# A change to a kernel

A Trainium2 kernel in Tile. Each change is traced through the code before it is run; then its result is given, and at the end why.

## The inputs

From the reference program:

~~~python
D_MODEL = 1024
BATCH = 1
SEQ = 512
DEPTH = 1
MIX_WIDTH = D_MODEL
MOBA_WIDTH = MIX_WIDTH // 2
MOBA_HEAD_DIM = 64
MOBA_HEADS = MOBA_WIDTH // MOBA_HEAD_DIM
MOBA_BLOCK = 256
MOBA_TOPK = 3
QUERY_CHUNK = 128
GDN_WIDTH = MIX_WIDTH - MOBA_WIDTH
GDN_HEAD_DIM = 128
GDN_HEADS = GDN_WIDTH // GDN_HEAD_DIM
GDN_CONV = 4
GDN_CHUNK = 64
IN_SPLITS = (MOBA_WIDTH,) * 4 + (GDN_WIDTH,) * 4 + (GDN_HEADS, GDN_HEADS)
IN_WIDTH = sum(IN_SPLITS)
RMS_EPS = 1e-6
NEG_INF = -1e30
CHUNK = 64
EPS = 1e-6
LRU_WIDTH = D_MODEL
LRU_HEADS = 8
LRU_HEAD_DIM = LRU_WIDTH // LRU_HEADS
LRU_CONV = 4
LRU_C = 8.0
CONV_WIDTH = D_MODEL
CONV_GROUPS = 8
CONV_K = 3
N_BRANCHES = 2
IN_COLS = 2 * LRU_WIDTH + 3 * CONV_WIDTH + N_BRANCHES * D_MODEL
PEER_HEADS = 8
PEER_NKEYS = 128
PEER_N = PEER_NKEYS * PEER_NKEYS
PEER_DKEY = 256
PEER_HALF = PEER_DKEY // 2
PEER_TOPK = 16
PEER_BLOCK = 128
_drawn_inputs = setup_inputs
def setup_inputs(seed=0):
    out = dict(first_inputs(seed))
    for name, value in second_inputs(seed + 1).items():
        if name != "x":
            out[name + "_2"] = value
    return out
def setup_inputs(seed=0):
    import zlib
    import numpy as np
    out = dict(_drawn_inputs(seed))
    spreads = {}
    factors = {'norm1_g_2': 2.831,
     'conv_a_b_2': 15.427,
     'b_a_2': 64.0,
     'b_x_2': 64.0,
     'norm2_g_2': 26.392,
     'final_g_2': 8.077}
    for name, (base, spread) in spreads.items():
        noise = np.random.default_rng([zlib.crc32(name.encode()), seed]).standard_normal(out[name].shape)
        drawn = base * np.exp(spread * noise) if base else spread * noise
        out[name] = __import__('jax').numpy.asarray(drawn.astype(out[name].dtype))
    for name, factor in factors.items():
        out[name] = (out[name] * factor).astype(out[name].dtype)
    return out
~~~

## The kernel

This version passes the check below. Parts that the changes do not touch are left out, as marked.

~~~python
from contextlib import ExitStack
import numpy as np
import concourse.bass as bass
import concourse.tile as tile
from concourse import mybir
F32 = mybir.dt.float32
F32R = mybir.dt.float32r
I32 = mybir.dt.int32
BF16 = mybir.dt.bfloat16
U32 = mybir.dt.uint32
AF = mybir.ActivationFunctionType
OP = mybir.AluOpType
AX = mybir.AxisListType
PSUM = bass.MemoryType.PSUM
T = 512
KD = 8
NEG = -1.0e30
DIST_MASK = 1.0e32
C_ID, C_U, C_M = 0, 128, 256
LEVELS = [1, 2, 4, 8, 16, 32, 64]
C_DIST = C_M + 128 * len(LEVELS)
C_IOTA = C_DIST + 512
C_W = C_IOTA + 128
def make_const():
# ... lines 25 to 28 left out
    for n, b in enumerate(LEVELS):
        blk = (p[:, None] // (2 * b)) == (p[None, :] // (2 * b))
# ... lines 31 to 37 left out
VEC = {}
# ... lines 39 to 41 left out
    VEC[_n] = (_off, _w)
    _off += _w
VEC_W = _off
# ... lines 45 to 85 left out
class K:
    pass
def first_loads(g, xr):
    nc = g.nc
    g.w0 = wblock_load(g, g.a["w1"][0])
    for k in range(KD):
        nc.sync.dma_start(xr[:, k, :], g.a["xT"][:, k, :])
    nc.sync.dma_start(g.cst, g.a["cst"])
def setup(g, tc, ctx, a):
    nc = tc.nc
    g.nc, g.tc, g.a = nc, tc, a
    g.const = ctx.enter_context(tc.tile_pool(name="const", bufs=1))
    g.wp = ctx.enter_context(tc.tile_pool(name="wp", bufs=WB))
    g.cst = g.const.tile([128, C_W], F32, name="cst")
    g.vec = g.const.tile([128, VEC_W], F32, name="vec")
    nc.sync.dma_start(g.vec, a["vec"])
    g.nhalf = g.const.tile([128, 64], F32, name="nhalf")
    nc.vector.memset(g.nhalf, -0.5)
    g.ones = g.const.tile([128, 1], F32, name="ones")
    nc.vector.memset(g.ones, 1.0)
    g.ident = g.cst[:, C_ID:C_ID + 128]
def vec(g, name, i, n=1):
    o, w = VEC[name]
    return g.vec[:, o + i:o + i + n]
def split(g, hi, lo, src, lo_eng=None):
    nc = g.nc
    nc.scalar.copy(hi, src)
    return (lo_eng or nc.vector).tensor_tensor(out=lo, in0=src, in1=hi.bitcast(F32), op=OP.subtract)
def wblock_load(g, src, k=KD, width=128):
    raw = g.wp.tile([128, k, width], F32, name="wraw", tag="wraw")
    g.nc.sync.dma_start(raw, src)
    return raw
def wblock(g, src, k=KD, width=128, lo_eng=None, ret=False, raw=None):
    nc = g.nc
    if raw is None:
        raw = wblock_load(g, src, k, width)
    hi = g.wp.tile([128, k, width], F32R, name="whi", tag="whi")
# ... lines 123 to 137 stand in the diff
    t = [pool.tile([128, n], F32, name=f"sp{i}") for i in range(4)]
    nc.scalar.activation(t[0], z, AF.Abs)
    nc.scalar.activation(t[1], t[0], AF.Exp, scale=-1.0)
    nc.vector.tensor_scalar(out=t[2], in0=t[1], scalar1=2.0, scalar2=None, op0=OP.add)
    nc.vector.reciprocal(t[2], t[2])
    nc.vector.tensor_tensor(out=t[1], in0=t[1], in1=t[2], op=OP.mult)
    nc.vector.tensor_tensor(out=t[2], in0=t[1], in1=t[1], op=OP.mult)
    nc.vector.tensor_scalar(out=t[3], in0=t[2], scalar1=1.0 / 17, scalar2=None, op0=OP.mult)
    for c in (15, 13, 11, 9, 7, 5, 3):
        nc.vector.scalar_tensor_tensor(t[3], t[3], 1.0 / c, t[2], op0=OP.add, op1=OP.mult)
    nc.vector.tensor_scalar(out=t[3], in0=t[3], scalar1=1.0, scalar2=None, op0=OP.add)
    nc.vector.scalar_tensor_tensor(t[3], t[3], 2.0, t[1], op0=OP.mult, op1=OP.mult)
    nc.vector.scalar_tensor_tensor(out, z, 0.0, t[3], op0=OP.max, op1=OP.add)
def scaled_split(g, hi, lo, x, name):
    nc = g.nc
    for k in range(KD):
        nc.scalar.activation(hi[:, k, :], x[:, k, :], AF.Copy, scale=vec(g, name, k))
        nc.vector.scalar_tensor_tensor(lo[:, k, :], x[:, k, :], vec(g, name, k), hi[:, k, :].bitcast(F32),
                                       op0=OP.mult, op1=OP.subtract)
def rms_sum(g, pool, src):
    nc = g.nc
    acc = pool.tile([128, T], F32, name="sacc", tag="cacc")
    for k in range(KD):
        if k == 0:
            nc.scalar.activation(acc, src(k), AF.Square)
        else:
            s = pool.tile([128, T], F32, name="ssq", tag="cth")
            nc.scalar.activation(s, src(k), AF.Square)
            nc.vector.tensor_tensor(out=acc, in0=acc, in1=s, op=OP.add)
    return acc
def rms_finish(g, pool, acc, rb, rtok, dim=1024, eps=1e-6):
    nc = g.nc
    st = g.pg.tile([128, 512], F32, name="st", tag="pg")
    for tt in range(4):
        nc.tensor.matmul(st[:, tt:tt + 1], acc[:, tt * 128:(tt + 1) * 128], g.ones, start=True, stop=True)
    ms = pool.tile([128, 4], F32, name="ms")
    nc.vector.tensor_scalar(out=ms, in0=st[:, :4], scalar1=1.0 / dim, scalar2=eps, op0=OP.mult, op1=OP.add)
    nc.gpsimd.tensor_tensor(out=rtok, in0=ms, in1=g.nhalf[:, :4], op=OP.pow)
    bc = g.pg.tile([128, 512], F32, name="bc", tag="pg")
    for tt in range(4):
        nc.tensor.transpose(bc[:, tt * 128:(tt + 1) * 128], rtok[:, tt:tt + 1].to_broadcast([128, 128]), g.ident)
# ... lines 179 to 219 stand in the diff
            return v
        def mm(o, l, r):
# ... lines 222 to 231 stand in the diff
            for t in (2, 1, 0):
# ... lines 233 to 280 stand in the diff
                for b in range(4):
                    mm(stp[:, qi * 4 + b:qi * 4 + b + 1], s2[:, b * 128:(b + 1) * 128], g.ones)
            rl2 = R.tile([128, 2, 4], F32, name="rl2")
            f2 = rl2.rearrange("p q b -> p (q b)")
            V.tensor_scalar(out=f2, in0=stp[:, :8], scalar1=1e-6, scalar2=None, op0=OP.add)
            nc.gpsimd.tensor_tensor(out=f2, in0=f2, in1=g.nhalf[:, :8], op=OP.pow)
            rk, rq = rl2[:, 0, :], rl2[:, 1, :]
            fv = R.tile([128, 4], F32, name="fv")
            fa = R.tile([128, 4], F32, name="fa")
            fk = R.tile([128, 4], F32, name="fk")
            fq = R.tile([128, 4], F32, name="fq")
            V.tensor_tensor(out=fv, in0=rk, in1=beta[:, :, h], op=OP.mult)
# ... lines 293 to 368 stand in the diff
                    V.tensor_copy(S2, pS[:, :128])
                else:
                    V.scalar_tensor_tensor(S2, S, el[:, b:b + 1], pS[:, :128], op0=OP.mult, op1=OP.add)
                S = S2
            so = R.tile([128, 4], F32, name="so")
            junk = R.tile([128, 128], F32, name="junk")
            for b in range(4):
                nc.scalar.activation(junk, po[:, b, :], AF.Square, scale=fq[:, b:b + 1], accum_out=so[:, b:b + 1])
            V.tensor_scalar(out=so, in0=so, scalar1=1.0 / 128, scalar2=1e-6, op0=OP.mult, op1=OP.add)
# ... lines 378 to 459 stand in the diff
    nc = g.nc
    V = nc.vector
    g.sp4 = g.const.tile([128, 8], F32, name="sp4")
    g.nsp4 = g.const.tile([128, 8], F32, name="nsp4")
    g.bh = g.const.tile([128, 16], F32, name="bh")
    with tc.tile_pool(name="lc", bufs=1) as P:
        o, w = VEC["lam"]
        nl = P.tile([128, 8], F32, name="nl")
        V.tensor_scalar(out=nl, in0=g.vec[:, o:o + 8], scalar1=-1.0, scalar2=None, op0=OP.mult)
        softplus(g, P, g.sp4, nl, 8)
    V.tensor_scalar(out=g.nsp4, in0=g.sp4, scalar1=-4.0, scalar2=None, op0=OP.mult)
    V.tensor_scalar(out=g.sp4, in0=g.sp4, scalar1=4.0, scalar2=None, op0=OP.mult)
    o, w = VEC["ba"]
    V.tensor_scalar(out=g.bh, in0=g.vec[:, o:o + 16], scalar1=0.5, scalar2=None, op0=OP.mult)
def block2(g, xr):
    nc, tc = g.nc, g.tc
    V = nc.vector
    with ExitStack() as ctx:
        P = ctx.enter_context(tc.tile_pool(name="b2", bufs=1, reuse_waits="tile"))
        R = ctx.enter_context(tc.tile_pool(name="b2r", bufs=2, reuse_waits="tile"))
        pb = g.pg
# ... lines 481 to 483 left out
        xhi = P.tile([128, 8, T], F32R, name="xhi")
        xlo = P.tile([128, 8, T], F32R, name="xlo")
        scaled_split(g, xhi, xlo, xr, "n1")
        rb = P.tile([128, T], F32, name="rb")
        rtok = P.tile([128, 4], F32, name="rtok")
        blk = [0]
        ahead = []
        def emit_tile():
            w = wblock(g, g.a["w2"][blk[0]])
            blk[0] += 1
            return proj_tile(g, w, xhi, xlo)
        def next_tile():
            return ahead.pop(0) if ahead else emit_tile()
        ssum = rms_sum(g, R, lambda k: xr[:, k, :])
        ahead += [emit_tile() for _ in range(2)]
        rms_finish(g, R, ssum, rb, rtok)
        mhi = P.tile([128, 8, T], F32R, name="mhi")
        mlo = P.tile([128, 8, T], F32R, name="mlo")
        def scaled(nm, out=None, half=False):
# ... lines 503 to 508 left out
        for i in range(8):
# ... lines 510 to 537 left out
            V.tensor_tensor_scan(hs, av, ti, 0.0, op0=OP.mult, op1=OP.add)
            ga = scaled("ga")
            g2 = t("g2")
            nc.scalar.activation(g2, ga, AF.Square)
            V.tensor_scalar(out=g2, in0=g2, scalar1=GC, scalar2=1.0, op0=OP.mult, op1=OP.add)
            nc.gpsimd.tensor_tensor(out=g2, in0=g2, in1=ga, op=OP.mult)
            nc.scalar.activation(g2, g2, AF.Tanh, scale=GS)
            V.scalar_tensor_tensor(g2, g2, 1.0, ga, op0=OP.add, op1=OP.mult)
# ... lines 546 to 550 left out
            nc.gpsimd.tensor_tensor(out=vb, in0=vb, in1=rb, op=OP.mult)
            V.tensor_tensor(out=cb[:, 2:2 + T], in0=next_tile(), in1=vb, op=OP.mult)
            bw = lambda k: vec(g, "cbw", i * 3 + k)
            yb = t("yb")
            nc.scalar.activation(yb, cb[:, 2:2 + T], AF.Copy, scale=bw(2))
            for k in (1, 0):
                V.scalar_tensor_tensor(yb, cb[:, k:k + T], bw(k), yb, op0=OP.mult, op1=OP.add)
            nc.gpsimd.tensor_tensor(out=yb, in0=yb, in1=bb, op=OP.mult)
            ma = scaled("ma", half=True)
            nc.scalar.activation(ma, ma, AF.Tanh)
            V.scalar_tensor_tensor(ma, ma, 1.0, hs, op0=OP.add, op1=OP.mult)
            mb = scaled("mb", half=True)
            nc.scalar.activation(mb, mb, AF.Tanh)
            V.scalar_tensor_tensor(mb, mb, 1.0, yb, op0=OP.add, op1=OP.mult)
            V.scalar_tensor_tensor(ma, ma, 0.5, mb, op0=OP.mult, op1=OP.add)
            nc.scalar.activation(mhi[:, i, :], ma, AF.Copy, scale=0.5)
            V.scalar_tensor_tensor(mlo[:, i, :], ma, 0.5, mhi[:, i, :].bitcast(F32), op0=OP.mult, op1=OP.subtract)
        for k in range(KD):
            ps = proj_tile(g, wblock(g, g.a["wo2"][k]), mhi, mlo)
            V.tensor_tensor(out=xr[:, k, :], in0=ps, in1=xr[:, k, :], op=OP.add)
GT = [0]
DT = [1, 2, 3]
ND = len(DT) * 128
TB = 32
NEXP = 128
START = [0]
for _a in range(8):
# ... lines 578 to 584 stand in the diff
    L = g.L
    pt = g.pg
    g.xtok = {tt: L.tile([128, 1024], F32, name=f"xtok{tt}") for tt in GT}
    g.xnt = {tt: L.tile([128, 1024], F32, name=f"xnt{tt}") for tt in GT}
    g.xhi = L.tile([128, 8, T], F32R, name="xhi")
    g.xlo = L.tile([128, 8, T], F32R, name="xlo")
    g.idxf = L.tile([128, 4, 128], F32, name="idxf")
    g.wgt = L.tile([128, 4, 128], F32, name="wgt")
    with ExitStack() as c2:
        P = c2.enter_context(tc.tile_pool(name="pq", bufs=1, reuse_waits="tile"))
        R = c2.enter_context(tc.tile_pool(name="pqr", bufs=2, reuse_waits="tile"))
        rank = P.tile([128, NCAND, 32], BF16, name="rank")
        nc.gpsimd.tensor_copy(rank, g.cst[:, C_IOTA:C_IOTA + NCAND, None].to_broadcast([128, NCAND, 32]))
        sk = P.tile([128, 16, 128], F32, name="sk")
        nc.sync.dma_start(sk, g.a["sk"])
        rb = P.tile([128, T], F32, name="rb")
        rtok = P.tile([128, 4], F32, name="rtok")
        rms_stats(g, R, lambda k: xr[:, k, :], rb, rtok)
        for k in range(KD):
            xn = R.tile([128, T], F32, name="xn")
            V.scalar_tensor_tensor(xn, xr[:, k, :], vec(g, "n2", k), rb, op0=OP.mult, op1=OP.mult)
            split(g, g.xhi[:, k, :], g.xlo[:, k, :], xn)
            for tt in GT:
                ps = pt.tile([128, 512], F32, name="tp", tag="pg")
                nc.tensor.transpose(ps[:, :128], xn[:, tt * 128:(tt + 1) * 128], g.ident)
                nc.scalar.copy(g.xnt[tt][:, k * 128:(k + 1) * 128], ps[:, :128])
        for h in range(8):
            val = R.tile([128, 4, 2, 16], F32, name="val")
            ind = R.tile([128, 4, 2, 16], U32, name="ind")
            for e in range(2):
                hp = 2 * h + e
                ps = proj_tile(g, wblock(g, g.a["wq"][hp]), g.xhi, g.xlo)
                qT = R.tile([128, T], F32, name="qT")
                nc.scalar.copy(qT, ps)
                ps = pt.tile([128, 512], F32, name="scp", tag="pg")
                for tt in range(4):
                    nc.tensor.matmul(ps[:, tt * 128:(tt + 1) * 128], qT[:, tt * 128:(tt + 1) * 128], sk[:, hp, :],
                                     start=True, stop=True)
                sc = R.tile([128, 4, 128], F32, name="sc")
                nc.scalar.copy(sc, ps.rearrange("p (a b) -> p a b", a=4))
# ... lines 625 to 665 left out
                ps = pt.tile([128, 512], F32, name="xp", tag="pg")
# ... lines 667 to 670 left out
    V = g.nc.vector
    n = x.shape[-1]
    y = pool.tile([128, 128], F32, name="t16")
    V.max(out=v[:, 0:8], in_=x)
    V.max_index(out=i[:, 0:8], in_max=v[:, 0:8], in_values=x)
    V.match_replace(out=y[:, :n], in_to_replace=v[:, 0:8], in_values=x, imm_value=-3.0e38)
    V.max(out=v[:, 8:16], in_=y[:, :n])
    V.max_index(out=i[:, 8:16], in_max=v[:, 8:16], in_values=y[:, :n])
def gate_matrix(g, gd):
    nc, tc = g.nc, g.tc
    V = nc.vector
    nb = 0
    with tc.tile_pool(name="peg", bufs=2, reuse_waits="tile") as R:
        iota = R.tile([128, 128, 4], BF16, name="iota", bufs=1)
        nc.gpsimd.tensor_copy(iota, g.cst[:, C_IOTA:C_IOTA + 128, None].to_broadcast([128, 128, 4]))
        for m, tt in enumerate(DT):
# ... lines 687 to 691 left out
            wT = R.tile([128, 128], F32, name="wT")
# ... lines 693 to 698 left out
            for b in range(128 // TB):
                stage = R.tile([128, 128, TB], F32, name="stage")
                for q in range(TB // 4):
# ... lines 702 to 706 left out
                    A = R.tile([128, 4, 128], F32, name="A")
# ... lines 708 to 717 left out
def peer_experts(g, out, xr, gd):
    nc, tc = g.nc, g.tc
    V = nc.vector
    NB = ND // TB
    with ExitStack() as ctx:
        P = ctx.enter_context(tc.tile_pool(name="pe", bufs=1, reuse_waits="tile"))
        R = ctx.enter_context(tc.tile_pool(name="per", bufs=2, reuse_waits="tile"))
        pu = g.ps2
        pa = ctx.enter_context(tc.tile_pool(name="pa", bufs=1, reuse_waits="tile", space=PSUM))
# ... lines 727 to 729 left out
        for tt in GT:
# ... lines 731 to 763 left out
        done = 0
        acc = [[pa.tile([128, 512], F32, name=f"acc{m}{e}") for e in range(2)] for m in range(len(DT))]
        c0 = DT[0] * 128
        for m, tt in enumerate(DT):
# ... lines 768 to 776 left out
        for n in range(NEXP + LAG):
            if n < NEXP:
                uh, ul, last = wblock(g, g.a["uT"][n], ret=True)
# ... lines 780 to 788 left out
            if i % 4 == 0:
                gt = R.tile([128, NB, 4, TB], F32, name="gate")
# ... lines 791 to 795 left out
            split(g, ch, cl, act)
# ... lines 797 to 800 left out
            x = split(g, vh, vl, vr, V if n < NEXP else nc.gpsimd)
            if n >= NEXP:
                last = x
            for m in range(len(DT)):
                ts = slice(m * 128, (m + 1) * 128)
                for l, r in ((ch, vh), (ch, vl), (cl, vh)):
                    for e in range(2):
                        es = slice(e * 512, (e + 1) * 512)
                        nc.tensor.matmul(acc[m][e], l[:, ts], r[:, es], start=False, stop=i == NEXP - 1 and l is cl)
            spent += 8 if n < NEXP else 4
            with tc.issue_after(last.ins):
                while done < min(len(steps), len(steps) * spent // (total - 40)):
                    f, s, i = steps[done]
                    f(s, i)
                    done += 1
        for m, tt in enumerate(DT):
            h = R.tile([128, 1024], F32, name="h", tag="row", bufs=3)
            for e in range(2):
                nc.scalar.copy(h[:, e * 512:(e + 1) * 512], acc[m][e])
            finish(h, tt)
def body(tc, a, out):
    nc = tc.nc
    g = K()
    with ExitStack() as ctx:
        setup(g, tc, ctx, a)
        g.xp = ctx.enter_context(tc.tile_pool(name="xp", bufs=1))
        xr = g.xp.tile([128, 8, T], F32, name="xr", tag="xr")
# ... lines 828 to 835 stand in the diff
            g.act = ctx.enter_context(tc.tile_pool(name="act", bufs=RUN, reuse_waits="tile"))
            peer_query(g, xr)
            gd = D.tile([ND // TB, 128, 128 * TB], F32, name="gd")
            gate_matrix(g, gd)
        peer_experts(g, out, xr, gd)
def kernel(**inputs):
    import concourse.bacc as bacc
    from concourse.bass_utils import run_bass_kernel_spmd
    nc = bacc.Bacc("TRN2", target_bir_lowering=False, num_devices=1)
    arrays = host(inputs)
    aps = {n: nc.dram_tensor(n, a.shape, mybir.dt.from_np(a.dtype), kind="ExternalInput").ap() for n, a in arrays.items()}
    out = nc.dram_tensor("out", (T, 1024), F32, kind="ExternalOutput").ap()
# ... lines 848 to 851 left out
~~~

## The check

Each version is built for the chip and then run in the instruction-level simulator with its race detector on. The run must end, and the outputs must be finite and agree with the reference within bounds. A version can fail by a data race, a semaphore race, a deadlock, NaN or inf, wrong values, a read of memory that it has not written, or a refusal by the build. The simulator fills memory that was never written with NaN and refuses most reads of bytes that still belong to an earlier tile. Tile gives a tile its slot at its first write; tiles of one tag take their slots in the order in which the code first writes them, while other ready work may be reordered; a deadlock over slots is found when the kernel is built.

## Change 1, to the kernel above

~~~diff
--- before.py
+++ after.py
@@ -123,15 +123,19 @@
     lo = g.wp.tile([128, k, width], F32R, name="wlo", tag="wlo")
     last = split(g, hi, lo, raw, lo_eng or nc.gpsimd)
     return (hi, lo, last) if ret else (hi, lo)
-def mm3(g, out, whi, wlo, xhi, xlo, ks):
+def mm3_steps(g, out, whi, wlo, xhi, xlo, ks):
     nc = g.nc
     ps = [(w, x, k) for w, x in ((whi, xhi), (wlo, xhi), (whi, xlo)) for k in ks]
     for j, (w, x, k) in enumerate(ps):
         nc.tensor.matmul(out, w(k), x(k), start=j == 0, stop=j == len(ps) - 1)
-def proj_tile(g, w, xhi, xlo):
+        yield
+def mm3(*args):
+    for _ in mm3_steps(*args):
+        pass
+def proj_tile(g, w, xhi, xlo, ks=range(KD)):
     ps = g.pmm.tile([128, 512], F32, name="mm", tag="mm")
     hi, lo = w
-    mm3(g, ps, lambda k: hi[:, k, :], lambda k: lo[:, k, :], lambda k: xhi[:, k, :], lambda k: xlo[:, k, :], range(KD))
+    mm3(g, ps, lambda k: hi[:, k, :], lambda k: lo[:, k, :], lambda k: xhi[:, k, :], lambda k: xlo[:, k, :], ks)
     return ps
 def softplus(g, pool, out, z, n):
     nc = g.nc
@@ -179,41 +183,26 @@
     nc.scalar.copy(rb, bc)
 def rms_stats(g, pool, src, rb, rtok):
     rms_finish(g, pool, rms_sum(g, pool, src), rb, rtok)
+FILL = 6
+LAGT = 30
+NCH = {"g": 2, "a": 1}
+CINB = 1
+UT = "A"
 def block1(g, xr):
     nc, tc = g.nc, g.tc
     V = nc.vector
     with ExitStack() as ctx:
         P = ctx.enter_context(tc.tile_pool(name="b1", bufs=1, reuse_waits="tile"))
         R = ctx.enter_context(tc.tile_pool(name="b1r", bufs=2, reuse_waits="tile"))
-        pg = g.pg
         xhi = P.tile([128, 8, T], F32R, name="xhi")
         xlo = P.tile([128, 8, T], F32R, name="xlo")
-        scaled_split(g, xhi, xlo, xr, "npre")
         rb = P.tile([128, T], F32, name="rb")
         rtok = P.tile([128, 4], F32, name="rtok")
-        blk = [0]
-        ahead = []
-        def emit_tile():
-            w = wblock(g, g.a["w1"][blk[0]], raw=None if blk[0] else g.w0)
-            blk[0] += 1
-            return proj_tile(g, w, xhi, xlo)
-        def next_tile():
-            return ahead.pop(0) if ahead else emit_tile()
-        ssum = rms_sum(g, R, lambda k: xr[:, k, :])
-        ahead += [emit_tile() for _ in range(2)]
-        rms_finish(g, R, ssum, rb, rtok)
-        gate = P.tile([128, 8], F32, name="gate")
-        nc.sync.dma_start(gate, g.a["gate"])
-        nea = P.tile([128, 4], F32, name="nea")
-        nc.scalar.activation(nea, gate[:, 0:4], AF.Exp)
-        V.tensor_scalar(out=nea, in0=nea, scalar1=-1.0, scalar2=None, op0=OP.mult)
-        o, w = VEC["convw"]
-        convw = P.tile([128, 48], F32, name="convwh")
-        V.tensor_scalar(out=convw, in0=g.vec[:, o:o + w], scalar1=0.5, scalar2=None, op0=OP.mult)
-        mixed = P.tile([128, 8, T], F32, name="mixed")
-        t4 = lambda nm, tag=None, bufs=1: R.tile([128, 4, 128], F32, name=nm, tag=tag or nm, bufs=bufs)
-        def four(fn):
-            ps = pg.tile([128, 512], F32, name="f4", tag="pg")
+        mixed = None
+        fl = lambda t: t.rearrange("p a b -> p (a b)")
+        t4 = lambda nm, tag=None, bufs=2: R.tile([128, 4, 128], F32, name=nm, tag=tag or nm, bufs=bufs)
+        def four(fn, tag="pg"):
+            ps = g.pg.tile([128, 512], F32, name="f4", tag=tag)
             v = ps.rearrange("p (b t) -> p b t", b=4)
             for b in range(4):
                 fn(v[:, b, :], b)
@@ -222,10 +211,21 @@
             nc.tensor.matmul(o, l, r, start=True, stop=True)
         mask = lambda n: g.cst[:, None, C_M + 128 * n:C_M + 128 * (n + 1)].to_broadcast([128, 4, 128])
         idb = g.ident[:, None, :].to_broadcast([128, 4, 128])
-        def conv_silu(ci, nm):
-            cin = R.tile([128, 3 + T], F32, name="cin", tag="cin")
+        res, early, pss = {}, {}, []
+        def tile_mm(i):
+            if i in early:
+                res["ps"] = early.pop(i)
+                return
+            w = wblock(g, g.a["w1"][i], raw=None if i else g.w0)
+            ps = g.pmm.tile([128, 512], F32, name="mm", tag="mm")
+            yield from mm3_steps(g, ps, lambda k: w[0][:, k, :], lambda k: w[1][:, k, :], lambda k: xhi[:, k, :],
+                                 lambda k: xlo[:, k, :], range(KD))
+            res["ps"] = ps
+        def conv_silu(i, ci, nm, key):
+            yield from tile_mm(i)
+            cin = R.tile([128, 3 + T], F32, name="cin", tag="cin", bufs=CINB)
             nc.gpsimd.memset(cin[:, 0:3], 0.0)
-            V.tensor_tensor(out=cin[:, 3:3 + T], in0=next_tile(), in1=rb, op=OP.mult)
+            V.tensor_tensor(out=cin[:, 3:3 + T], in0=res["ps"], in1=rb, op=OP.mult)
             w = lambda t: convw[:, ci * 4 + t:ci * 4 + t + 1]
             acc = R.tile([128, T], F32, name="acc", tag="cacc")
             nc.scalar.activation(acc, cin[:, 3:3 + T], AF.Copy, scale=w(3))
@@ -233,48 +233,39 @@
                 V.scalar_tensor_tensor(acc, cin[:, t:t + T], w(t), acc, op0=OP.mult, op1=OP.add)
             th = R.tile([128, T], F32, name="th", tag="cth")
             nc.scalar.activation(th, acc, AF.Tanh)
-            dst = R.tile([128, 4, 128], F32, name=nm, tag=nm)
+            dst = t4(nm)
             V.scalar_tensor_tensor(dst.rearrange("p b t -> p (b t)"), th, 1.0, acc, op0=OP.add, op1=OP.mult)
-            return dst
-        heads = [[conv_silu(4, "dk"), conv_silu(0, "dq"), conv_silu(8, "dv")]]
-        wba = P.tile([128, 8, 8], F32, name="wba")
-        nc.sync.dma_start(wba, g.a["wba"])
-        wbh = P.tile([128, 8, 8], F32R, name="wbh")
-        wbl = P.tile([128, 8, 8], F32R, name="wbl")
-        split(g, wbh, wbl, wba)
-        beta = P.tile([128, 4, 4], F32, name="beta")
-        gl_ = P.tile([128, 4, 4], F32, name="gl_")
-        z = P.tile([128, 4, 4], F32, name="z")
-        ps = pg.tile([128, 512], F32, name="bap", tag="pg")
-        for tt in range(4):
-            ts = slice(tt * 128, (tt + 1) * 128)
-            mm3(g, ps[:, tt * 8:tt * 8 + 8], lambda k: xhi[:, k, ts], lambda k: xlo[:, k, ts], lambda k: wbh[:, k, :],
-                lambda k: wbl[:, k, :], range(KD))
-        ba = ps[:, :32].rearrange("p (a b) -> p a b", a=4)
-        rt3 = rtok[:, :, None].to_broadcast([128, 4, 4])
-        V.tensor_tensor(out=beta, in0=ba[:, :, 0:4], in1=rt3, op=OP.mult)
-        V.tensor_tensor(out=z, in0=ba[:, :, 4:8], in1=rt3, op=OP.mult)
-        V.tensor_tensor(out=z, in0=z, in1=gate[:, None, 4:8].to_broadcast([128, 4, 4]), op=OP.add)
-        fl = lambda t: t.rearrange("p a b -> p (a b)")
-        nc.scalar.activation(beta, beta, AF.Tanh, scale=0.5)
-        V.tensor_scalar(out=beta, in0=beta, scalar1=0.5, scalar2=0.5, op0=OP.mult, op1=OP.add)
-        softplus(g, P, fl(gl_), fl(z), 16)
-        V.tensor_tensor(out=gl_, in0=gl_, in1=nea[:, None, :].to_broadcast([128, 4, 4]), op=OP.mult)
-        ps = pg.tile([128, 512], F32, name="gcp", tag="pg")
-        nc.tensor.matmul(ps[:, :16], g.cst[:, C_U:C_U + 128], fl(gl_), start=True, stop=True)
-        nc.tensor.matmul(ps[:, 16:32], g.ones.to_broadcast([128, 128]), fl(gl_), start=True, stop=True)
-        gc = P.tile([128, 4, 4], F32, name="gc")
-        ngc = P.tile([128, 4, 4], F32, name="ngc")
-        egc = P.tile([128, 4, 4], F32, name="egc")
-        egl = P.tile([128, 4, 4], F32, name="egl")
-        V.tensor_copy(fl(gc), ps[:, :16])
-        V.tensor_scalar(out=fl(ngc), in0=ps[:, :16], scalar1=-1.0, scalar2=None, op0=OP.mult)
-        nc.scalar.activation(egc, gc, AF.Exp)
-        V.tensor_tensor(out=fl(egl), in0=ps[:, 16:32], in1=fl(gc), op=OP.subtract)
-        nc.scalar.activation(egl, egl, AF.Exp)
+            res[key] = dst
+        def attn_in(i, nm, scale, key):
+            yield from tile_mm(i)
+            t = R.tile([128, T], F32, name=nm)
+            V.scalar_tensor_tensor(t, res["ps"], scale, rb, op0=OP.mult, op1=OP.mult)
+            res[key] = t
+        def gate_in(i, k):
+            yield from tile_mm(i)
+            zh = R.tile([128, T], F32, name="zh", tag="cacc")
+            V.scalar_tensor_tensor(zh, res["ps"], 0.5, rb, op0=OP.mult, op1=OP.mult)
+            th = R.tile([128, T], F32, name="zt", tag="cth")
+            nc.scalar.activation(th, zh, AF.Tanh)
+            V.scalar_tensor_tensor(zg[:, k, :], th, 1.0, zh, op0=OP.add, op1=OP.mult)
+            res["z", k] = True
+        def filler():
+            for i in range(2):
+                yield from tile_mm(i)
+                pss.append(res["ps"])
+            early.update(enumerate(pss))
+            for j in range(4):
+                yield from conv_silu(6 * j, 4 + j, "dk", ("dk", j))
+                yield from conv_silu(6 * j + 1, j, "dq", ("dq", j))
+                yield from conv_silu(6 * j + 2, 8 + j, "dv", ("dv", j))
+                yield from attn_in(6 * j + 3, "qT", 0.125, ("q", j))
+                yield from attn_in(6 * j + 4, "kT", 1.0, ("k", j))
+                yield from attn_in(6 * j + 5, "vT", 1.0, ("v", j))
+            for i, k in enumerate((4, 5, 6, 7, 0, 1, 2, 3)):
+                yield from gate_in(24 + i, k)
         def gdn(h):
-            dk, dq, dv = heads[0] if h == 0 else [conv_silu(c + h, nm) for c, nm in ((4, "dk"), (0, "dq"), (8, "dv"))]
-            stp = pg.tile([128, 512], F32, name="l2p", tag="pg")
+            dk, dq, dv = [res.pop((n, h)) for n in ("dk", "dq", "dv")]
+            stp = g.pg.tile([128, 512], F32, name="l2p", tag="pg")
             for qi, src in enumerate((dk, dq)):
                 s2 = R.tile([128, T], F32, name="s2", tag="cth")
                 nc.scalar.activation(s2, src.rearrange("p b t -> p (b t)"), AF.Square)
@@ -293,76 +284,85 @@
             V.tensor_tensor(out=fa, in0=fv, in1=rk, op=OP.mult)
             V.tensor_tensor(out=fk, in0=fa, in1=egc[:, :, h], op=OP.mult)
             V.tensor_scalar(out=fq, in0=rq, scalar1=128.0 ** -0.5, scalar2=None, op0=OP.mult)
+            yield
             gb = four(lambda o, b: nc.tensor.transpose(o, gc[:, b, h:h + 1].to_broadcast([128, 128]), g.ident))
-            E = t4("E")
+            E = t4("E", "cth")
             nc.scalar.activation(E, gb, AF.Exp)
             dec = t4("dec")
             for b in range(4):
                 nc.scalar.activation(dec[:, b, :], gb[:, b, :], AF.Abs, bias=ngc[:, b, h:h + 1])
             nc.scalar.activation(dec, dec, AF.Exp, scale=-1.0)
-            qd = t4("qd", bufs=2)
+            qd = t4("qd")
             nc.gpsimd.tensor_tensor(out=qd, in0=dq, in1=E, op=OP.mult)
             el = R.tile([128, 4], F32, name="el")
             nc.gpsimd.tensor_copy(el, E[:, :, 127])
+            yield
             ps = four(lambda o, b: mm(o, dk[:, b, :], dk[:, b, :]))
             A = t4("A")
             for b in range(4):
                 V.scalar_tensor_tensor(A[:, b, :], ps[:, b, :], fa[:, b:b + 1], dec[:, b, :], op0=OP.mult, op1=OP.mult)
+            A1 = t4("A1", "Ab")
+            nc.gpsimd.tensor_tensor(out=A1, in0=A, in1=mask(0), op=OP.mult)
+            D = t4("D")
+            nc.gpsimd.tensor_tensor(out=D, in0=idb, in1=A1, op=OP.subtract)
+            yield
             ps = four(lambda o, b: mm(o, dk[:, b, :], dq[:, b, :]))
-            it = t4("it", bufs=2)
+            it = t4("it")
             V.tensor_tensor(out=it, in0=ps, in1=dec, op=OP.mult)
             nc.gpsimd.tensor_tensor(out=it, in0=it, in1=g.cst[:, None, C_U:C_U + 128].to_broadcast([128, 4, 128]), op=OP.mult)
+            yield
             ps = four(lambda o, b: nc.tensor.transpose(o, dk[:, b, :], g.ident))
             kb = t4("kb")
-            kd = t4("kd", bufs=2)
+            kd = t4("kd")
             V.tensor_tensor(out=kb, in0=ps, in1=fk[:, :, None].to_broadcast([128, 4, 128]), op=OP.mult)
             for b in range(4):
                 nc.scalar.activation(kd[:, b, :], ps[:, b, :], AF.Copy, scale=egl[:, b, h:h + 1])
+            yield
             ps = four(lambda o, b: nc.tensor.transpose(o, dv[:, b, :], g.ident))
             vb = t4("vb")
             for b in range(4):
                 nc.scalar.activation(vb[:, b, :], ps[:, b, :], AF.Copy, scale=fv[:, b:b + 1])
-            A1 = t4("A1", "Ab", 2)
-            nc.gpsimd.tensor_tensor(out=A1, in0=A, in1=mask(0), op=OP.mult)
-            D = t4("D", bufs=2)
-            nc.gpsimd.tensor_tensor(out=D, in0=idb, in1=A1, op=OP.subtract)
+            yield
             ps = four(lambda o, b: nc.tensor.transpose(o, A1[:, b, :], g.ident))
-            X = t4("X", bufs=2)
+            X = t4("X")
             V.tensor_tensor(out=X, in0=idb, in1=ps, op=OP.subtract)
             for n in range(1, len(LEVELS)):
-                Ab = t4("Abn", "Ab", 2)
+                Ab = t4("Abn", "Ab")
                 nc.gpsimd.tensor_tensor(out=Ab, in0=A, in1=mask(n), op=OP.mult)
+                yield
                 ps = four(lambda o, b: mm(o, Ab[:, b, :], X[:, b, :]))
                 p1 = t4("p1")
                 nc.scalar.copy(p1, ps)
+                yield
                 ps = four(lambda o, b: mm(o, D[:, b, :], p1[:, b, :]))
-                X2 = t4("X2", "X", 2)
-                V.tensor_tensor(out=X2, in0=X, in1=ps, op=OP.subtract)
+                V.tensor_tensor(out=X, in0=X, in1=ps, op=OP.subtract)
                 if n < len(LEVELS) - 1:
-                    ps = four(lambda o, b: nc.tensor.transpose(o, X2[:, b, :], g.ident))
-                    D = t4("D2", "D", 2)
+                    yield
+                    ps = four(lambda o, b: nc.tensor.transpose(o, X[:, b, :], g.ident))
                     nc.scalar.copy(D, ps)
-                X = X2
+            yield
             ps = four(lambda o, b: mm(o, X[:, b, :], vb[:, b, :]))
-            u = t4("u", bufs=2)
+            u = t4("u", UT)
             nc.scalar.copy(u, ps)
             ps = four(lambda o, b: mm(o, kb[:, b, :], X[:, b, :]))
-            wT = t4("wT", bufs=2)
+            wT = t4("wT")
             nc.scalar.copy(wT, ps)
             po = g.ps2.tile([128, 512], F32, name="po", tag="pu").rearrange("p (b t) -> p b t", b=4)
             S = None
             for b in range(4):
                 vn = u[:, b, :]
+                yield
                 if S is not None:
-                    pw = pg.tile([128, 512], F32, name="pw", tag="pg")
+                    pw = g.pg.tile([128, 512], F32, name="pw", tag="pg")
                     mm(pw[:, :128], wT[:, b, :], S)
                     vn = R.tile([128, 128], F32, name="vn")
                     V.tensor_tensor(out=vn, in0=u[:, b, :], in1=pw[:, :128], op=OP.subtract)
                     nc.tensor.matmul(po[:, b, :], qd[:, b, :], S, start=True, stop=False)
+                    yield
                 nc.tensor.matmul(po[:, b, :], it[:, b, :], vn, start=S is None, stop=True)
                 if b == 3:
                     break
-                pS = pg.tile([128, 512], F32, name="pS", tag="pg")
+                pS = g.pg.tile([128, 512], F32, name="pS", tag="pg")
                 mm(pS[:, :128], kd[:, b, :], vn)
                 S2 = R.tile([128, 128], F32, name="S2", tag="S")
                 if S is None:
@@ -378,82 +378,175 @@
             ro = R.tile([128, 4], F32, name="ro")
             nc.gpsimd.tensor_tensor(out=ro, in0=so, in1=g.nhalf[:, :4], op=OP.pow)
             V.tensor_tensor(out=ro, in0=ro, in1=fq, op=OP.mult)
-            on = t4("on")
+            on = t4("on", bufs=1)
             V.tensor_tensor(out=on, in0=po, in1=ro[:, :, None].to_broadcast([128, 4, 128]), op=OP.mult)
+            yield
+            yield
+            yield
             ps = four(lambda o, b: nc.tensor.transpose(o, on[:, b, :], g.ident))
             nc.scalar.activation(mixed[:, 4 + h, :].rearrange("p (b t) -> p b t", b=4), ps, AF.Copy, scale=vec(g, "gnw", 0))
         def attn(j):
-            qT = R.tile([128, T], F32, name="qT")
-            V.scalar_tensor_tensor(qT, next_tile(), 0.125, rb, op0=OP.mult, op1=OP.mult)
-            kT = R.tile([128, T], F32, name="kT")
-            V.tensor_tensor(out=kT, in0=next_tile(), in1=rb, op=OP.mult)
-            vT = R.tile([128, T], F32, name="vT", bufs=1)
-            V.tensor_tensor(out=vT, in0=next_tile(), in1=rb, op=OP.mult)
-            ps = four(lambda o, b: nc.tensor.transpose(o, vT[:, b * 128:(b + 1) * 128], g.ident))
-            vt = t4("vt", bufs=2)
+            qT, kT, vT = [res.pop((n, j)) for n in ("q", "k", "v")]
+            ps = four(lambda o, b: nc.tensor.transpose(o, vT[:, b * 128:(b + 1) * 128], g.ident), "pt")
+            vt = t4("vt", bufs=1)
             nc.scalar.copy(vt, ps)
+            yield
             po = g.ps2.tile([128, 512], F32, name="pa", tag="pu").rearrange("p (b e d) -> p b e d", b=4, e=2)
             lsum = R.tile([128, 4, 2], F32, name="lsum")
-            for qt in range(4):
-                ql = slice(qt * 128, (qt + 1) * 128)
+            items = [(qt, e) for qt in range(4) for e in range(2)]
+            soft = {}
+            def scores(qt, e):
                 n = (qt + 1) * 128
-                for e in range(2):
-                    hp = slice(e * 64, e * 64 + 64)
-                    sc = pg.tile([128, 512], F32, name="s_", tag="pg")
-                    mm(sc[:, :n], qT[hp, ql], kT[hp, :n])
-                    lg = R.tile([128, 512], F32, name="lg")
-                    dist = g.cst[:, C_DIST + 384 - qt * 128:C_DIST + 512]
-                    V.scalar_tensor_tensor(lg[:, :n], dist, -(2.0 ** -(2 * j + e + 1)), sc[:, :n], op0=OP.mult, op1=OP.add)
-                    nmx = R.tile([128, 1], F32, name="nmx")
-                    V.tensor_reduce(out=nmx, in_=lg[:, :n], axis=AX.X, op=OP.max, negate=True)
-                    nc.scalar.activation(lg[:, :n], lg[:, :n], AF.Exp, bias=nmx, accum_out=lsum[:, qt, e:e + 1])
-                    pt = pg.tile([128, 512], F32, name="pt", tag="pg")
-                    for k in range(qt + 1):
-                        nc.tensor.transpose(pt[:, k * 128:(k + 1) * 128], lg[:, k * 128:(k + 1) * 128], g.ident)
-                    pts = R.tile([128, 512], F32, name="pts")
-                    nc.scalar.copy(pts[:, :n], pt[:, :n])
-                    for k in range(qt + 1):
-                        nc.tensor.matmul(po[:, qt, e, :], pts[:, k * 128:(k + 1) * 128], vt[:, k, hp], start=k == 0, stop=k == qt)
+                hp = slice(e * 64, e * 64 + 64)
+                sc = g.pg.tile([128, 512], F32, name="s_", tag="pt")
+                mm(sc[:, :n], qT[hp, qt * 128:(qt + 1) * 128], kT[hp, :n])
+                lg = R.tile([128, 512], F32, name="lg", bufs=3)
+                dist = g.cst[:, C_DIST + 384 - qt * 128:C_DIST + 512]
+                V.scalar_tensor_tensor(lg[:, :n], dist, -(2.0 ** -(2 * j + e + 1)), sc[:, :n], op0=OP.mult, op1=OP.add)
+                nmx = R.tile([128, 1], F32, name="nmx")
+                V.tensor_reduce(out=nmx, in_=lg[:, :n], axis=AX.X, op=OP.max, negate=True)
+                nc.scalar.activation(lg[:, :n], lg[:, :n], AF.Exp, bias=nmx, accum_out=lsum[:, qt, e:e + 1])
+                return lg
+            def transposes(qt, lg):
+                n = (qt + 1) * 128
+                pt = g.pg.tile([128, 512], F32, name="pt", tag="pt")
+                for k in range(qt + 1):
+                    nc.tensor.transpose(pt[:, k * 128:(k + 1) * 128], lg[:, k * 128:(k + 1) * 128], g.ident)
+                pts = R.tile([128, 512], F32, name="pts", tag="p1")
+                nc.scalar.copy(pts[:, :n], pt[:, :n])
+                return pts
+            def values(qt, e, pts):
+                for k in range(qt + 1):
+                    nc.tensor.matmul(po[:, qt, e, :], pts[:, k * 128:(k + 1) * 128], vt[:, k, e * 64:e * 64 + 64],
+                                     start=k == 0, stop=k == qt)
+            pts = {}
+            for i in range(len(items) + 4):
+                if 0 <= i - 4 < len(items):
+                    values(*items[i - 4], pts.pop(i - 4))
+                if i < len(items):
+                    soft[i] = scores(*items[i])
+                yield
+                if 0 <= i - 2 < len(items):
+                    pts[i - 2] = transposes(items[i - 2][0], soft.pop(i - 2))
+                yield
             rl = R.tile([128, 4, 2], F32, name="rl")
             V.reciprocal(rl, lsum)
-            oa = t4("oa", "on")
+            oa = t4("oa", "on", 1)
             V.tensor_tensor(out=oa.rearrange("p b (e d) -> p b e d", e=2), in0=po,
                             in1=rl[:, :, :, None].to_broadcast([128, 4, 2, 64]), op=OP.mult)
-            ps = four(lambda o, b: nc.tensor.transpose(o, oa[:, b, :], g.ident))
+            yield
+            yield
+            ps = four(lambda o, b: nc.tensor.transpose(o, oa[:, b, :], g.ident), "pt")
             nc.scalar.copy(mixed[:, j, :].rearrange("p (b t) -> p b t", b=4), ps)
-        for h in range(4):
-            gdn(h)
-            attn(h)
-        mhi = P.tile([128, 8, T], F32R, name="mhi", tag="xhi")
-        mlo = P.tile([128, 8, T], F32R, name="mlo", tag="xlo")
-        zt = []
-        for k in (4, 5, 6, 7, 0, 1, 2, 3):
-            zh = R.tile([128, T], F32, name="zh", tag="cacc")
-            V.scalar_tensor_tensor(zh, next_tile(), 0.5, rb, op0=OP.mult, op1=OP.mult)
-            th = R.tile([128, T], F32, name="zt", tag="cth")
-            nc.scalar.activation(th, zh, AF.Tanh)
-            V.scalar_tensor_tensor(zh, th, 1.0, zh, op0=OP.add, op1=OP.mult)
-            nc.gpsimd.tensor_tensor(out=mixed[:, k, :], in0=mixed[:, k, :], in1=zh, op=OP.mult)
-        for k in range(KD):
-            split(g, mhi[:, k, :], mlo[:, k, :], mixed[:, k, :])
-        mo = P.tile([128, 8, T], F32, name="mo", tag="mixed")
-        for k in range(KD):
-            ps = proj_tile(g, wblock(g, g.a["wo1"][k]), mhi, mlo)
-            nc.scalar.activation(mo[:, k, :], ps, AF.Copy, scale=vec(g, "npost", k))
-            s2 = R.tile([128, T], F32, name="mosq", tag="cth")
-            nc.scalar.activation(s2, ps, AF.Square)
-            if k == 0:
-                osum = R.tile([128, T], F32, name="osum", tag="cacc")
-                V.tensor_copy(osum, s2)
-            else:
-                V.tensor_tensor(out=osum, in0=osum, in1=s2, op=OP.add)
-        rb2 = P.tile([128, T], F32, name="rb2", tag="rb")
-        rt2 = P.tile([128, 4], F32, name="rt2", tag="rtok")
-        rms_finish(g, R, osum, rb2, rt2)
+        scaled_split(g, xhi, xlo, xr, "npre")
+        gate = P.tile([128, 8], F32, name="gate")
+        nc.sync.dma_start(gate, g.a["gate"])
+        nea = P.tile([128, 4], F32, name="nea")
+        nc.scalar.activation(nea, gate[:, 0:4], AF.Exp)
+        V.tensor_scalar(out=nea, in0=nea, scalar1=-1.0, scalar2=None, op0=OP.mult)
+        o, w = VEC["convw"]
+        convw = P.tile([128, 48], F32, name="convwh")
+        V.tensor_scalar(out=convw, in0=g.vec[:, o:o + w], scalar1=0.5, scalar2=None, op0=OP.mult)
+        wba = P.tile([128, 8, 8], F32, name="wba")
+        nc.sync.dma_start(wba, g.a["wba"])
+        wbh = P.tile([128, 8, 8], F32R, name="wbh")
+        wbl = P.tile([128, 8, 8], F32R, name="wbl")
+        split(g, wbh, wbl, wba)
+        ssum = rms_sum(g, R, lambda k: xr[:, k, :])
+        fill = filler()
+        state = {"n": 0, "live": True}
+        def pump(n):
+            for _ in range(n):
+                if not state["live"]:
+                    return
+                try:
+                    next(fill)
+                    state["n"] += 1
+                except StopIteration:
+                    state["live"] = False
+        with tc.manual_schedule(engines={mybir.EngineType.PE}) if MANUAL else ExitStack():
+            pump(48)
+            rms_finish(g, R, ssum, rb, rtok)
+            beta = P.tile([128, 4, 4], F32, name="beta")
+            gl_ = P.tile([128, 4, 4], F32, name="gl_")
+            z = P.tile([128, 4, 4], F32, name="z")
+            ps = g.pg.tile([128, 512], F32, name="bap", tag="pg")
+            for tt in range(4):
+                ts = slice(tt * 128, (tt + 1) * 128)
+                mm3(g, ps[:, tt * 8:tt * 8 + 8], lambda k: xhi[:, k, ts], lambda k: xlo[:, k, ts], lambda k: wbh[:, k, :],
+                    lambda k: wbl[:, k, :], range(KD))
+            ba = ps[:, :32].rearrange("p (a b) -> p a b", a=4)
+            rt3 = rtok[:, :, None].to_broadcast([128, 4, 4])
+            V.tensor_tensor(out=beta, in0=ba[:, :, 0:4], in1=rt3, op=OP.mult)
+            V.tensor_tensor(out=z, in0=ba[:, :, 4:8], in1=rt3, op=OP.mult)
+            V.tensor_tensor(out=z, in0=z, in1=gate[:, None, 4:8].to_broadcast([128, 4, 4]), op=OP.add)
+            nc.scalar.activation(beta, beta, AF.Tanh, scale=0.5)
+            V.tensor_scalar(out=beta, in0=beta, scalar1=0.5, scalar2=0.5, op0=OP.mult, op1=OP.add)
+            softplus(g, P, fl(gl_), fl(z), 16)
+            V.tensor_tensor(out=gl_, in0=gl_, in1=nea[:, None, :].to_broadcast([128, 4, 4]), op=OP.mult)
+            pump(40)
+            ps = g.pg.tile([128, 512], F32, name="gcp", tag="pg")
+            nc.tensor.matmul(ps[:, :16], g.cst[:, C_U:C_U + 128], fl(gl_), start=True, stop=True)
+            nc.tensor.matmul(ps[:, 16:32], g.ones.to_broadcast([128, 128]), fl(gl_), start=True, stop=True)
+            gc = P.tile([128, 4, 4], F32, name="gc")
+            ngc = P.tile([128, 4, 4], F32, name="ngc")
+            egc = P.tile([128, 4, 4], F32, name="egc")
+            egl = P.tile([128, 4, 4], F32, name="egl")
+            V.tensor_copy(fl(gc), ps[:, :16])
+            V.tensor_scalar(out=fl(ngc), in0=ps[:, :16], scalar1=-1.0, scalar2=None, op0=OP.mult)
+            nc.scalar.activation(egc, gc, AF.Exp)
+            V.tensor_tensor(out=fl(egl), in0=ps[:, 16:32], in1=fl(gc), op=OP.subtract)
+            nc.scalar.activation(egl, egl, AF.Exp)
+            mixed = g.xp.tile([128, 8, T], F32, name="mixed", tag="xr")
+            zg = P.tile([128, 8, T], F32, name="zg")
+            ready = {}
+            todo = {"g": list(range(4)), "a": list(range(4))}
+            run = []
+            while todo["g"] or todo["a"] or run or state["live"]:
+                for kind, last, mk in (("g", "dv", gdn), ("a", "v", attn)):
+                    if todo[kind] and sum(1 for c in run if c[0] == kind) < NCH[kind]:
+                        h = todo[kind][0]
+                        if (last, h) in res:
+                            r = ready.setdefault((kind, h), state["n"])
+                            if state["n"] - r >= LAGT or not state["live"]:
+                                todo[kind].pop(0)
+                                run.append((kind, mk(h)))
+                for c in list(run):
+                    try:
+                        next(c[1])
+                    except StopIteration:
+                        run.remove(c)
+                    pump(FILL if len(run) < 3 else FILL // 2)
+                if not run:
+                    pump(FILL)
+            mhi = P.tile([128, 8, T], F32R, name="mhi", tag="xhi")
+            mlo = P.tile([128, 8, T], F32R, name="mlo", tag="xlo")
+            for k in (4, 5, 6, 7, 0, 1, 2, 3):
+                V.tensor_tensor(out=mixed[:, k, :], in0=mixed[:, k, :], in1=zg[:, k, :], op=OP.mult)
+                split(g, mhi[:, k, :], mlo[:, k, :], mixed[:, k, :])
+            xk = [R.tile([128, T], F32, name=f"xk{k}", tag=("dk", "dq", "dv", "qT")[k % 4]) for k in range(KD)]
+            for k in range(KD):
+                nc.sync.dma_start(xk[k], g.a["xT"][:, k, :])
+            mo = g.xp.tile([128, 8, T], F32, name="mo", tag="xr")
+            for k in range(KD):
+                ps = proj_tile(g, wblock(g, g.a["wo1"][k]), mhi, mlo, (4, 5, 6, 7, 0, 1, 2, 3))
+                nc.scalar.activation(mo[:, k, :], ps, AF.Copy, scale=vec(g, "npost", k))
+                s2 = R.tile([128, T], F32, name="mosq", tag="cth")
+                nc.scalar.activation(s2, ps, AF.Square)
+                if k == 0:
+                    osum = R.tile([128, T], F32, name="osum", tag="cacc")
+                    V.tensor_copy(osum, s2)
+                else:
+                    V.tensor_tensor(out=osum, in0=osum, in1=s2, op=OP.add)
+            rb2 = P.tile([128, T], F32, name="rb2", tag="rb")
+            rt2 = P.tile([128, 4], F32, name="rt2", tag="rtok")
+            rms_finish(g, R, osum, rb2, rt2)
         for k in range(KD):
             e = nc.gpsimd if k in (2, 5, 7) else V
             e.tensor_tensor(out=mo[:, k, :], in0=mo[:, k, :], in1=rb2, op=OP.mult)
-            e.tensor_tensor(out=xr[:, k, :], in0=mo[:, k, :], in1=xr[:, k, :], op=OP.add)
+            e.tensor_tensor(out=mo[:, k, :], in0=mo[:, k, :], in1=xk[k], op=OP.add)
+        return mo
+MANUAL = True
 GC = 0.044715
 GS = float(np.sqrt(2.0 / np.pi))
 def lru_constants(g, tc):
@@ -578,7 +671,7 @@
     START.append(START[-1] + 16 // (_a + 1))
 NCAND = START[-1] + 8
 RUN = 32
-PM = 3
+PM = 2
 def peer_query(g, xr):
     nc, tc = g.nc, g.tc
     V = nc.vector
@@ -828,8 +921,8 @@
         first_loads(g, xr)
         g.ps2 = ctx.enter_context(tc.tile_pool(name="ps2", bufs=2, space=PSUM))
         D = ctx.enter_context(tc.tile_pool(name="ped", bufs=1, space=bass.MemoryType.DRAM))
-        with tc.tile_pool(name="pmm", bufs=PM, space=PSUM) as g.pmm, tc.tile_pool(name="pg", bufs=6 - PM, space=PSUM) as g.pg:
-            block1(g, xr)
+        with tc.tile_pool(name="pmm", bufs=PM, space=PSUM) as g.pmm, tc.tile_pool(name="pg", bufs=2, space=PSUM) as g.pg:
+            xr = block1(g, xr)
             lru_constants(g, tc)
             block2(g, xr)
             g.L = ctx.enter_context(tc.tile_pool(name="L", bufs=1, reuse_waits="tile"))
~~~

### Trace

1. Hunks in order.
- `mm3` becomes the generator `mm3_steps`, one yield per matmul. `proj_tile` gains `ks`.
- The `block1` head gains `FILL = 6`, `LAGT = 30`, `NCH`, `CINB = 1` and `UT`. `four` gains a PSUM tag, and `t4` defaults to two buffers.
- `conv_silu`, `attn_in` and `gate_in` become generators, chained in `filler()`. Their results go to `res`, in pool R (bufs=2) under tags dk, dq, dv, qT, kT, vT.
- `gdn` and `attn` gain yields. `E` moves to tag cth, `u` to tag A and `pts` to tag p1. `X` and `D` are updated in place.
- The driver loop runs under `tc.manual_schedule(engines={mybir.EngineType.PE})`. `mixed` and `mo` take the xr slot, and `xk` reloads x.
- `PM = 2`; pool pg has bufs=2 with two tags, pg and pt. `xr = block1(g, xr)`.

2. PSUM space. pmm takes 2 banks, pg takes 2 for tag pg and 2 for tag pt, and ps2 takes 2. That makes 8, the number the Trainium skill gives per partition. Later users of `g.pg` such as `peer_query` use tag pg. This fits.

3. Is the order of w1 blocks kept? The old order was dk0, dq0, dv0, q0, k0, v0, dk1 and so on, then eight gates. The new indices `6 * j` to `6 * j + 5` and `24 + i` are the same order. Tiles 0 and 1 are computed before `rb` exists and kept in `early`. `pump(48)` covers exactly 2 x 24 matmuls, so the first read of `rb` comes in the 49th `next`, after `rms_finish`. Closed by `pump(48)` standing before `rms_finish`.

4. Is the xr slot reused safely? Old `xr` is read by `scaled_split` and `rms_sum`, both emitted before `mixed` is made, and none of its later readers remain in `block1`. The final add reads `xk[k]`, loaded from `g.a["xT"]`, the same source as `first_loads`. `mo` takes the slot after the splits of `mixed`. `body` rebinds `xr` to the returned `mo`. No stale handle is left.

5. In-place `D` and `X` in `gdn`. `nc.scalar.copy(D, ps)` writes D after the matmuls that read it, and reads `ps`, a transpose of X. Tile tracks the write after read. `V.tensor_tensor(out=X, in0=X, in1=ps...)` is elementwise with a single PSUM input. Both are legal.

6. Now slots against the fixed PE order. The filler can run ahead of the consumers, while each of the R tags dk, dq, dv, qT, kT and vT holds two tiles. A filler tile i >= 2 issues matmuls at filler counts 24i+1 to 24(i+1), and its evacuation is emitted at count 24(i+1)+1. So dv0 is at 73, v0 (tile 5) at 145, dv1 at 217, q2 (tile 15) at 385, q3 (tile 21) at 529 and k3 (tile 22) at 553.

7. Steps per consumer. `gdn` yields 6 times before the levels, 5 x 3 + 2 = 17 in them, 1 before `u`, 7 in the b loop and 3 at the end: 34, so 35 calls. `attn` yields once, then 12 x 2, then 2: 27, so 28 calls. `scores` of item i happens in call 2 + 2i, so the last of eight reads `qT` and `kT` in call 16.

8. Running the driver. After `pump(48)` and `pump(40)` the count is 88, and dv0's ready mark is 88. Pumps of 6 bring it to 118, where gdn0 starts. With one runner each round adds 6. At 148 v0 is seen, and at 178 attn0 starts, gdn0 having made 10 calls. With two runners a round adds 12: 190, 202, 214, 226 (dv1 seen), 238, 250, 262. At 262 gdn1 starts; gdn0 has 17 calls and attn0 has 7. With three runners a round adds 9.

9. Is q2 at 385 safe? attn0 makes call 16 in the ninth such round, count 334. That releases q0 before q2 needs its slot. dk2 at 313 needs gdn0's fifth call, long past; dk3 at 457 needs gdn1's fifth, at about 300. These hold.

10. Continuing. gdn0's 35th call comes in the round starting at 415. That round then adds 6 three times and ends at 433, where gdn2 gets its ready mark, since the mark is set only when `sum(...) < NCH[kind]`. Rounds end at 445 and 457. The next holds attn0's 28th call and ends at 469. There gdn2 starts (469 - 433 = 36), and only there does attn1 get its mark, because `NCH` allows one attention. Rounds end at 481, 493 and 505 need checking: a round with two runners adds 12.

11. That last line lists 481 as a round end, but it is midway: the rounds from 469 end at 481 = 469 + 12, then 493, then 505. At 493 the lag is 24, below `LAGT`; at 505 it is 36, so attn1 starts at 505 with three runners. Its call 16 therefore falls in the round starting at 505 + 15 x 9 = 640.

12. What happens to q3? At count 529 the filler emits `V.scalar_tensor_tensor(t, res["ps"], scale, rb, ...)` into `R.tile([128, T], F32, name=nm)`, tag qT. q0's slot is taken by q2, whose reader attn2 has not begun; q1's slot waits for attn1's call 16. So this VectorE write must wait for PE matmuls emitted near 640. k3 at 553 is held the same way by k1.

13. Does PE reach those matmuls? Tile 21 stays in its pmm bank until the q3 write reads it. Tile 22 takes the other bank and its reader, the k3 write, is also blocked. Tile 23's first matmul, count 553, needs a pmm slot, and there are only two. With PE manually scheduled in code order, that matmul stands before attn1's call 16 on PE. The cycle is: tile 23 matmul, bank of tile 21, q3 write, q1 slot, attn1 scores, behind tile 23 on PE. Reordering VectorE does not break it, since the q3 write itself lacks a slot.

14. Could the schedule slip free? Filler count and call order are fixed in Python, and 553 against 640 is a margin of nearly ten rounds. Only a `manual_schedule` that may reorder PE would avoid it; its body is not printed, but its name and PE-only argument point to code order.

15. Other places. Tag pu: attn0 and gdn0 release before gdn1 and attn1 need it. Tag A: `u` waits on `A` reads already emitted. Neither adds an earlier fault.

16. Weighing: arithmetic, spaces and operands look sound. The slot cycle over qT, kT and pmm is deterministic and would be met while building. The forecast is a deadlock.

Verdict before the run: it deadlocks (chance of passing: 12 in 100).

### Result

The version deadlocked.

~~~text
DeadlockException: Deadlock detected!
Tile xk5_3202 (needed by I-3210, InstDMACopy from kernel.py::529) is waiting for a slot of tag 'dq' of pool 'b1r' (bufs=2); all of that tag's slots are held by dq_1717, xk1_3198.
Tile xk4_3201 (needed by I-3209, InstDMACopy from kernel.py::529) is waiting for a slot of tag 'dk' of pool 'b1r' (bufs=2); all of that tag's slots are held by dk_1630, xk0_3197.
Tile qT_1908 (needed by I-1909, InstTensorScalarPtr from kernel.py::242) is waiting for a slot of tag 'qT' (without tag= or offset=, a tile's tag is its name) of pool 'b1r' (bufs=2); all of that tag's slots are held by qT_1441, qT_879.
Tile xk6_3203 (needed by I-3211, InstDMACopy from kernel.py::529) is waiting for a slot of tag 'dv' of pool 'b1r' (bufs=2); all of that tag's slots are held by dv_1804, xk2_3199.
Tile Abn_2215 (needed by I-2216, InstTensorTensor from kernel.py::331) is waiting for a slot of tag 'Ab' of pool 'b1r' (bufs=2); all of that tag's slots are held by Abn_2022, Abn_2107.
Tile mm_1987 (needed by I-1988, InstMatmult from kernel.py::130) is waiting for a slot of tag 'mm' (without tag= or offset=, a tile's tag is its name) of pool 'pmm' (bufs=2); all of that tag's slots are held by mm_1812, mm_1916.
Tile kT_1979 (needed by I-1980, InstTensorScalarPtr from kernel.py::242) is waiting for a slot of tag 'kT' (without tag= or offset=, a tile's tag is its name) of pool 'b1r' (bufs=2); all of that tag's slots are held by kT_1512, kT_936.
Tile whi_2203 (needed by I-2205, InstTensorCopy from kernel.py::112) is waiting for a slot of tag 'whi' (without tag= or offset=, a tile's tag is its name) of pool 'wp' (bufs=3); all of that tag's slots are held by whi_1983, whi_2073, whi_2141.
Tile wraw_2486 (needed by I-2487, InstDMACopy from kernel.py::116) is waiting for a slot of tag 'wraw' (without tag= or offset=, a tile's tag is its name) of pool 'wp' (bufs=3); all of that tag's slots are held by wraw_2201, wraw_2266, wraw_2385.
[cut]
~~~

## Trying a fix

Steps 12 and 13 found it. `qT_1908` and `kT_1979` are q3 and k3; `qT_879` and `kT_936` are head 1's. `mm_1812` and `mm_1916` are tiles 21 and 22, and `mm_1987` is tile 23. The filler must stop at 528 until attention 1 has read.

~~~diff
--- before.py
+++ after.py
@@ -426,4 +426,5 @@
                 if i < len(items):
                     soft[i] = scores(*items[i])
+                    res["qk", j] = i == len(items) - 1
                 yield
                 if 0 <= i - 2 < len(items):
@@ -456,7 +457,10 @@
         fill = filler()
         state = {"n": 0, "live": True}
+        def held():
+            j, r = divmod(state["n"] - 24 * 4, 24 * 6)
+            return r == 0 and 2 <= j < 4 and not res.get(("qk", j - 2))
         def pump(n):
             for _ in range(n):
-                if not state["live"]:
+                if not state["live"] or held():
                     return
                 try:
~~~

The filler stops at 384 or 528 until attention 0 or 1 has issued its last scores. Only 528 binds, and attention 1, started at 505, reaches call 16 without the filler. The q3 and k3 writes then follow their releases. `gdn` 3 starts 21 calls behind `gdn` 2, so tags S, on and pu should stay within their slots. No tile is added. A slot fault past count 553, or one in the left-out lines, remains the main risk. Chance of passing: 80 in 100.

The patched version passed the check.

The run confirms that holding the filler at 528 clears the build's deadlock and leaves values and races clean; the patched version was not run on a chip. The patch cures the fault for the check. The stop at 528 is sufficient but not strictly necessary, as the text before the run has it: by the cycle of step 13, the reads of head 1's `qT` need only stand on PE before tile 23's first matmul, the 553rd. A later stop was not run. It gives up filler matmuls between rounds until attention 1's sixteenth call. `held()` guards `qT` and, behind it, `kT`; `dk`, `dq` and `dv` still rest on the counts, and a similar guard on `gdn` would cover them.

## Why change 1 failed

With PE held to code order, the last PE read of a tile must stand before the first matmul that waits, here through a PSUM bank, on the refill of that tile's slot. Otherwise the refill holds its bank, and PE stops at that matmul with the read behind it. Emitting the refill after the last read is a simple way to keep this; a refill emitted earlier is harmless as long as a free bank lets PE reach the read. The rule follows from the finite slots and `manual_schedule(engines={mybir.EngineType.PE})`; `LAGT`, `NCH` and `FILL` only set a pace. Before the change each `attn(j)` drew its tiles and read them in one straight sequence.

On a chip. The build stops while the instructions are being ordered, so no program exists and nothing reaches a chip.

The trace in hindsight. Steps 12 and 13 decided it, and the message confirms their cycle.

Step 1 says that the results of all three generators go to `res` in tiles of pool R. That is false for `gate_in`, which writes `zg` in pool P and puts only a flag in `res`; nothing turned on it.

Step 11's "it is midway" is false: from 469, two runners add 12, so 481 is a round end, as step 10 lists it. The 505 start stands.

Step 11's 640 is also false, because it takes three runners throughout. gdn1 makes its 35th call in the round starting at 595, which then adds 6 three times and ends at 613. Rounds of two runners follow until gdn3 starts at 649, so attn1's call 16 falls in the round starting at 658. The 640 in steps 12 and 14 is wrong with it; the matmul at 553 still comes first, so the cycle stands.

Step 13 rested on `manual_schedule` keeping code order, a guess its unseen body left open; the deadlock, and the pass of the patched version, support it.

To carry over. When a generator that fills rotating buffers is interleaved with the consumers that free them and one engine is held to code order, check by count that the last read of each tile on that engine stands before the engine's first instruction that waits, directly or through other slots, on the refill of the tile's slot. Emitting every refill after the last use, on any engine, of the tile whose slot it takes is enough; an average pace that looks right is not.
